# A change to a kernel

A Trainium2 kernel in Tile. Each change is traced through the code before it is run; then its result is given, and at the end why.

## The inputs

From the reference program:

~~~python
D_MODEL = 1024
BATCH = 1
SEQ = 1024
DEPTH = 1
N_MEM = 256
D_MIX = D_MODEL
ML_HEADS = 4
ML_DH = D_MIX // 2 // ML_HEADS
ML_W = ML_HEADS * ML_DH
ML_CHUNK = 64
CONV_W = 4
FX_HEADS = 8
FX_DH = (D_MIX - ML_W) // FX_HEADS
FX_W = FX_HEADS * FX_DH
Q_BLOCK = 128
X_HEADS = 4
X_DH = D_MODEL // X_HEADS
D_FF = 4 * D_MODEL
EPS = 1e-6
IN_SIZES = (2 * ML_W, ML_W, ML_W, ML_HEADS, ML_HEADS, FX_W, FX_W, FX_W, FX_HEADS)
IN_COLS = 4 * ML_W + 2 * ML_HEADS + 3 * FX_W + FX_HEADS
kernel_name = "hymba_mlstm_fox_hybrid"
_drawn_inputs = setup_inputs
def setup_inputs(seed: int = 0) -> dict:
    key = jax.random.key(seed)
    ks = jax.random.split(key, 24)
    f32 = jnp.float32
    def w(k, shape, fan_in):
        return jax.random.normal(k, shape, f32) * (fan_in ** -0.5)
    def gain(k, shape):
        return 1.0 + 0.1 * jax.random.normal(k, shape, f32)
    def small(k, shape):
        return 0.01 * jax.random.normal(k, shape, f32)
    return {
        "x": jax.random.normal(ks[0], (BATCH, SEQ, D_MODEL), f32),
        "mem": jax.random.normal(ks[1], (BATCH, N_MEM, D_MODEL), f32),
        "ln1": gain(ks[2], (DEPTH, D_MODEL)),
        "w_in": w(ks[3], (DEPTH, D_MODEL, IN_COLS), D_MODEL),
        "ml_conv_w": w(ks[4], (DEPTH, CONV_W, 2 * ML_W), CONV_W),
        "ml_conv_b": small(ks[5], (DEPTH, 2 * ML_W)),
        "ml_b_i": small(ks[6], (DEPTH, ML_HEADS)),
        "ml_b_f": 3.0 + 0.1 * jax.random.normal(ks[7], (DEPTH, ML_HEADS), f32),
        "ml_norm": gain(ks[8], (DEPTH, ML_W)),
        "fx_b_f": 3.0 + 0.1 * jax.random.normal(ks[9], (DEPTH, FX_HEADS), f32),
        "w_out": w(ks[10], (DEPTH, D_MIX, D_MODEL), D_MIX),
        "ln_x": gain(ks[11], (DEPTH, D_MODEL)),
        "ln_mem": gain(ks[12], (DEPTH, D_MODEL)),
        "w_xq": w(ks[13], (DEPTH, D_MODEL, D_MODEL), D_MODEL),
        "w_xkv": w(ks[14], (DEPTH, D_MODEL, 2 * D_MODEL), D_MODEL),
        "w_xo": w(ks[15], (DEPTH, D_MODEL, D_MODEL), D_MODEL),
        "ln2": gain(ks[16], (DEPTH, D_MODEL)),
        "w_ff1": w(ks[17], (DEPTH, D_MODEL, D_FF), D_MODEL),
        "w_ff2": w(ks[18], (DEPTH, D_FF, D_MODEL), D_FF),
        "ln_f": gain(ks[19], (D_MODEL,)),
    }
def setup_inputs(seed=0):
    import zlib
    import numpy as np
    out = dict(_drawn_inputs(seed))
    spreads = {}
    factors = {'ml_conv_b': 8.0,
     'ml_b_i': 64.0,
     'ml_b_f': 30.192,
     'fx_b_f': 31.696,
     'ln_x': 5.23,
     'ln_mem': 3.704}
    for name, (base, spread) in spreads.items():
        noise = np.random.default_rng([zlib.crc32(name.encode()), seed]).standard_normal(out[name].shape)
        drawn = base * np.exp(spread * noise) if base else spread * noise
        out[name] = __import__('jax').numpy.asarray(drawn.astype(out[name].dtype))
    for name, factor in factors.items():
        out[name] = (out[name] * factor).astype(out[name].dtype)
    return out
~~~

## The kernel

This version passes the check below. Parts that the changes do not touch are left out, as marked.

~~~python
from contextlib import ExitStack, contextmanager
import numpy as np
import concourse.bass as bass
import concourse.tile as tile
from concourse import mybir
from concourse._compat import with_exitstack
F32 = mybir.dt.float32
F32R = mybir.dt.float32r
AF = mybir.ActivationFunctionType
ALU = mybir.AluOpType
PSUM = bass.MemoryType.PSUM
DRAM = bass.MemoryType.DRAM
COMPUTE = (mybir.EngineType.PE, mybir.EngineType.Activation, mybir.EngineType.DVE, mybir.EngineType.Pool)
P = 128
T = 1024
TH = 512
D = 1024
KT = D // P
# ... lines 19 to 22 left out
XH = 4
# ... lines 24 to 35 left out
def hybrid_layer(ctx: ExitStack, tc: tile.TileContext, a: dict, out: bass.AP):
    nc = tc.nc
    v, s, g = nc.vector, nc.scalar, nc.gpsimd
    pool = ctx.enter_context(tc.tile_pool(name="sb", bufs=1))
    psum = ctx.enter_context(tc.tile_pool(name="ps", bufs=1, space=PSUM))
    dram = ctx.enter_context(tc.tile_pool(name="dr", bufs=1, space=DRAM))
    count = [0]
    def name(tag):
        count[0] += 1
        return f"{tag}_{count[0]}"
    def sb(tag, shape, bufs, dt=F32):
        return pool.tile(shape, dt, tag=tag, name=name(tag), bufs=bufs)
    def act(dt=F32R):
        return sb("act", [P, 8, TH], 7, dt)
# ... lines 50 to 53 left out
    def w4(shape=(P, 1024), dt=F32):
        t = sb("w4", [P, 1024], 5, dt)[: shape[0]]
        return t.rearrange("p (a b) -> p a b", b=shape[2]) if len(shape) == 3 else t
    def z4():
        return sb("z4", [P, T + 3], 2)
    def w2(tag, n=512, dt=F32, p=P):
        return sb("r_" + tag, [P, 512], BUFS[tag], dt)[:p, :n]
    def col(tag, n=1, bufs=3):
        return sb("c_" + tag, [P, 8], bufs)[:, :n]
# ... lines 63 to 79 left out
    load = nc.sync.dma_start
# ... lines 81 to 120 left out
    def rotate(*tags):
        spare[tags] = spare.get(tags, -1) + 1
        return w2(tags[spare[tags] % len(tags)])
# ... lines 124 to 126 left out
    def weight_load(src, n=1024):
        raw = sb("wr", [P, 1024], 2)[:, :n]
        last_raw[:] = [load(raw, src)]
        return raw
    def weight_parts(raw):
        n = raw.shape[1]
        hi = sb("wh", [P, 1024], 3, F32R)[:, :n]
        lo = sb("wl", [P, 1024], 3, F32R)[:, :n]
# ... lines 135 to 168 left out
    def square_sum(acc, x, first, by=s, add=v, tag="c"):
        sq = acc if first else w2(tag)[:, : x.shape[-1]]
# ... lines 171 to 184 left out
    def to_row(dst, cols, n, at, bank=None):
# ... lines 186 to 193 left out
    def proj(w, x, tiles, kn=KT, order=None, into=None):
# ... lines 195 to 201 left out
    at = 0
# ... lines 203 to 205 left out
    kxd = dram.tile([XH, P, 2, 2, NM], F32, name="kxd")
    vxd = dram.tile([XH, P, 2, 2, NM], F32, name="vxd")
# ... lines 208 to 210 left out
    def mem_prepare():
        acc = w2("b")
        for i in range(KT // 2):
            if i == 2:
                yield
            raw = w2("f")
            load(raw.rearrange("p (k c) -> p k c", k=2), a["mem"][:, 2 * i : 2 * i + 2])
            square_sum(acc, raw, i == 0)
            hi = w2("p", dt=F32R)
# ... lines 220 to 244 left out
    raws = [sb("wr", [P, 1024], 2) for _ in range(2)]
    wg_raw = z4()[:, : KT * 16].rearrange("p (k c) -> p k c", k=KT)
    for k in range(KT):
        if k % 2 == 0:
            c = slice(k % 4 * 256, k % 4 * 256 + 512)
            load(raws[k // 4][:, c], a["w_mv"][0, k // 4, :, c])
# ... lines 251 to 258 left out
    ws = [(sb("wh", [P, 1024], 3, F32R), sb("wl", [P, 1024], 3, F32R)) for _ in range(2)] + [(w4(dt=F32R), z4()[:, :1024].bitcast(F32R))]
    ws = [both(w, lambda z: z[:, : n * WV].rearrange("p (k c) -> p k c", k=n)) for w, n in zip(ws, (3, 3, 2))]
    tiles = [[ps_tile(t)[:, :WV] for t in ts] for ts in (("mm", "tp", "m2", "tp"), ("sc", "sc", "sc"))]
    def cut_x(hf, k, n=1):
# ... lines 263 to 269 left out
    def cut_w(k):
        w = both(ws[k // 3], lambda z: z[:, k % 3, :256])
        split(*w, raws[k // 4][:, k % 4 * 256 : k % 4 * 256 + 256])
# ... lines 273 to 275 left out
    wide = [w4() for _ in range(3)]
# ... lines 277 to 281 left out
    small = w4()
# ... lines 283 to 346 left out
    on = w4((GW, T))
# ... lines 348 to 355 left out
        for hf in range(2):
# ... lines 357 to 360 left out
        for hf in range(2):
# ... lines 362 to 365 left out
        for hf in range(2):
# ... lines 367 to 377 left out
    def gate_cols():
# ... lines 379 to 383 left out
        cut = (w4(dt=F32R)[:GW], w4(dt=F32R)[:GW])
# ... lines 385 to 400 left out
    def conv_silu(n, hi, lo):
        w = weights(a["w_in"][n])
        z = z4()
        g.memset(z[:, 0:3], 0.0)
        for _, hf, ps in proj(w, h, 1):
            v.tensor_tensor(out=z[:, 3 + hf * TH : 3 + hf * TH + TH], in0=ps, in1=row[:, hf * TH : hf * TH + TH], op=ALU.mult)
        y = z4()[:, :T]
# ... lines 408 to 416 left out
    def carried(hd, y):
# ... lines 418 to 420 left out
        kw = w2("b")
# ... lines 422 to 426 left out
        kh, kl = w2("d", dt=F32R), w2("e", dt=F32R)
# ... lines 428 to 432 left out
        c32 = w2("c", P)
        s.activation(c32, ps[:, P : 2 * P], AF.Copy)
        v.tensor_tensor(out=c32, in0=ps[:, 0:P], in1=c32, op=ALU.add)
        c2 = w2("p", 2 * P, F32R)
# ... lines 437 to 441 left out
    def carry(hd, q, y, m1, c, n_):
        e = w2("c")
# ... lines 444 to 447 left out
        num, den = w2("f"), w2("b")
# ... lines 449 to 453 left out
    def ml_head(hd, q, k, og, num1, den1):
# ... lines 455 to 458 left out
        for hf in range(2):
            nmb = w2("a")
            load(nmb, rows[hd : hd + 1, hf * TH : hf * TH + TH].broadcast_to([P, TH]))
            num = ov_()
            acc = den1 if hf else w2("b")
            last = 4 * hf + 3
            for j in range(4 * hf, last + 1):
# ... lines 466 to 470 left out
                wt = acc if j == 0 else w2("c")
# ... lines 472 to 475 left out
                wh, wl = w2("d", dt=F32R), w2("e", dt=F32R)
# ... lines 477 to 481 left out
            sq = w2("c")
# ... lines 483 to 486 left out
            else:
                nsb = w2("f")
# ... lines 489 to 504 left out
        for hf in range(2):
            fb = w2("a")
# ... lines 507 to 515 left out
            yh, yl = w2("y", dt=F32R), y.bitcast(F32R)
# ... lines 517 to 520 left out
    def fx_project(which, n):
        w = weights(a["w_in"][12 + 4 * which + n])
        for _, hf, ps in proj(w, h, 1):
            lo = w2("p")
            v.scalar_tensor_tensor(out=lo, in0=ps, scalar=1.0 if which else FXD ** -0.5, in1=row[:, hf * TH : hf * TH + TH], op0=ALU.mult, op1=ALU.mult)
            hi = w2("p", dt=F32R)
# ... lines 527 to 535 left out
    def ml_project(hd):
        qk = quarters(F32R) if hd % 2 else [w4(dt=F32R) for _ in range(4)]
# ... lines 538 to 547 left out
        og = w4()
        for _, hf, ps in proj(weights(a["w_in"][8 + hd]), h, 1):
# ... lines 550 to 560 left out
    for hd in range(MLH):
# ... lines 562 to 566 left out
    for _ in range(2):
# ... lines 568 to 582 left out
    def fx_step():
        if coming:
            dst, src = coming.pop(0)
            load(dst.bitcast(F32), src)
    masks = []
    def mask():
        while masks:
            nc.tensor.matmul(masks.pop(0), identb, causal, start=False, stop=True)
# ... lines 591 to 626 left out
    class Values:
# ... lines 628 to 636 left out
        def cut(self):
            c = slice(self.d0 * P, TH)
            cut_turn[0] += 1
            if cut_turn[0] % 3:
                self.p = w2("d", dt=F32R), w2("e", dt=F32R)
            else:
                t = w4(dt=F32R)
# ... lines 644 to 654 left out
    def fx_close(hd, hf, ov):
        if hd % 2 == 0:
            om[hf] = w2("f")
        rng = slice(hd % 2 * FXD, hd % 2 * FXD + FXD)
        t = w2("c")
        s.activation(t[0:FXD], ov[FXD:], AF.Copy)
        v.tensor_tensor(out=om[hf][rng], in0=ov[0:FXD], in1=t[0:FXD], op=ALU.add)
    def fx_store(hd, hf):
        hi, lo = w2("y", dt=F32R), om[hf].bitcast(F32R)
# ... lines 664 to 667 left out
    def score_parts():
        for hd in range(FXH):
            for hf in range(2):
# ... lines 671 to 673 left out
                else:
                    t = [w4((P, 2, TH)) for _ in range(2)]
# ... lines 676 to 682 left out
    def fv_load(hd):
        t = w4((P, 8, P), F32R)
# ... lines 685 to 688 left out
        for hd in range(FXH):
# ... lines 690 to 697 left out
    x1d = dram.tile([2, P, KT, TH], F32, name="x1d")
    def mix_load(k0, k1, hf):
        t = act().rearrange("p (e k) c -> p e k c", e=2)
        for p_ in range(2):
            load(t[:, p_, : k1 - k0].bitcast(F32), mix[hf, p_, :, k0:k1])
        return [(t[:, 0, k], t[:, 1, k]) for k in range(k1 - k0)]
    def mix_tile(k, hf):
        t = z4()[:, :T].bitcast(F32R).rearrange("p (e c) -> p e c", e=2)
        for p_ in range(2):
# ... lines 707 to 750 left out
    def out_unit(hf, n):
# ... lines 752 to 761 left out
        def sink(x, ps):
            v.tensor_tensor(out=x, in0=ps, in1=x, op=ALU.add)
            load(x1d[hf, :, n], x)
        return [a["w_out_a"][n]], run
    units = []
    for n in range(XH):
        units += [key_unit(2 * n), value_unit(n), key_unit(2 * n + 1)]
    units += [out_unit(hf, n) for hf in range(2) for n in range(KT)]
    sources = [(u, src) for u, (srcs, _) in enumerate(units) for src in srcs]
    raws_, cuts_, halves = [], {}, [0]
    def raw_load():
        n = len(raws_)
        if n < len(sources):
            src = sources[n][1]
            raw = sb("wr", [P, 1024], 2)[:, : src.shape[-1]]
            last_raw[:] = [load(raw, src)]
            raws_.append(raw)
    def cut_half():
# ... lines 780 to 782 left out
        if e == 0:
            cuts_.setdefault(sources[n][0], []).append(tuple(sb(t, [P, 1024], 3, F32R)[:, :c] for t in ("wh", "wl")))
# ... lines 785 to 796 left out
    def filler():
        for u, (srcs, run) in enumerate(units):
            now[0] = u
            cut_for(u)
            yield from run(cuts_.pop(u))
# ... lines 802 to 806 left out
    def slot(values, until):
        with in_order():
# ... lines 809 to 811 left out
            while ended:
                fx_close(*ended[0])
                hd, hf, _ = ended.pop(0)
# ... lines 815 to 820 left out
            while adds and not closing and len(adds) >= (LAG if x else 1):
                y = adds.pop(0)
# ... lines 823 to 837 left out
            while exped:
                exped.pop(0).scale()
# ... lines 840 to 848 left out
            elif stores:
                fx_store(*stores.pop(0)[:2])
# ... lines 851 to 859 left out
            if until and n < len(sources) and (e or sum(u >= now[0] for u, _ in sources[:n]) < 3):
# ... lines 861 to 885 left out
    for step in fill:
        n, e = divmod(halves[0], 2)
        if n < len(sources) and (e or sum(u >= now[0] for u, _ in sources[:n]) < 3):
# ... lines 889 to 895 left out
    for hf in range(2):
        hi, lo = act(), act()
        acc = w2("b")
        def full_sink(n, hf, ps):
            t = rotate("p", "d", "e")
            with tc.issue_after(last_raw[0].ins):
                got = load(t, x1d[hf, :, n])
# ... lines 903 to 905 left out
            v.tensor_tensor(out=t, in0=ps, in1=t, op=ALU.add)
            done = load(x1d[hf, :, n], t)
            split(hi[:, n], lo[:, n], t, vec[:, VEC["ln_x"] + n :][:, 0:1])
            square_sum(acc, t, n == 0)
            if hf == 1 and n == KT - 3:
                mix_done.append(done)
            if hf and n == 2:
                rsqrt_sums(acc0, rcol[:, 0:4], 4)
            if hf and n == 4:
                row_second(0)
        def row_second(hf):
            at = slice(hf * TH, hf * TH + TH)
            to_row(row[:, at], rcol[:, 4 * hf : 4 * hf + 4], 4, rowd[2:3, at])
        out_proj(a["w_out_b"], mix_fx[hf], hf, full_sink)
        h2.append((hi, lo))
        acc0 = acc
    def cross_head(hd, hf):
        q = []
        for kk in range(2):
            t = [rotate(*tags).bitcast(F32R) for tags in ((("b",), ("c",)), (("p",), ("a", "y")))[kk]]
            for _, _, ps in proj(weights(a["w_xq"][2 * hd + kk]), h2, 1, order=[(hf, 0)], into=ps_tile(("mm", "m2")[kk])):
                split(*t, ps, 1.0 / 16.0)
            q.append(t)
        kx, vx = w4(dt=F32R), w4(dt=F32R)
        with tc.issue_after(mix_done[0].ins):
            load(kx.bitcast(F32), kxd[hd].rearrange("p e k c -> p (e k c)"))
            load(vx.bitcast(F32), vxd[hd].rearrange("p e m c -> p (e m c)"))
        kx, vx = (t.rearrange("p (e k c) -> p e k c", e=2, k=2) for t in (kx, vx))
        vx_parts = (vx[:, 0], vx[:, 1])
        pts = [(w2("d", dt=F32R), w2("e", dt=F32R)) for _ in range(2)]
        pr = (w4() if hf and hd == XH - 1 else z4()[:, :T]).rearrange("p (i c) -> p i c", i=4)
        den, rden, mxc = col("den", 4), col("rden", 4), col("mx", 4)
        sps = [sc().rearrange("p (i c) -> p i c", i=2) for _ in range(2)]
        for i in range(4):
            sp = sps[i // 2]
            for kk in range(2):
                mm3(sp[:, i % 2], both(q[kk], lambda z: z[:, i * P : (i + 1) * P]), (kx[:, 0, kk], kx[:, 1, kk]), kk == 0, kk == 1)
            if i % 2:
                v.tensor_reduce(out=mxc[:, i - 1 : i + 1], in_=sp, axis=mybir.AxisListType.X, op=ALU.max, negate=True)
                v.tensor_tensor(out=mxc[:, i - 1 : i + 1], in0=mxc[:, i - 1 : i + 1], in1=rcol[:, 4 * hf + i - 1 : 4 * hf + i + 1], op=ALU.mult)
        for i in range(4):
            s.activation(pr[:, i], sps[i // 2][:, i % 2], AF.Exp, bias=mxc[:, i : i + 1], scale=rcol[:, 4 * hf + i : 4 * hf + i + 1], accum_out=den[:, i : i + 1])
        v.reciprocal(rden, den)
        for i in range(4):
            g.tensor_scalar(out=pr[:, i], in0=pr[:, i], scalar1=rden[:, i : i + 1], scalar2=1.0, op0=ALU.mult, op1=ALU.mult)
        yield
        for m in range(2):
            ps = tp()
            for i in range(4):
                nc.tensor.transpose(ps[:, i * P : (i + 1) * P], pr[:, i, m * P : (m + 1) * P], ident)
            split(*pts[m], ps)
        for kk in range(2):
            n = 2 * hd + kk
            ov = ov_()
            for m in range(2):
                mm3(ov, both(vx_parts, lambda z: z[:, m, kk * P : (kk + 1) * P]), pts[m], m == 0, m == 1)
            o_sink(n, hf, ov)
    x2d = dram.tile([P, KT // 2, 2, 2, TH], F32, name="x2d")
    ys, free = [{}, {}], []
    def y_next(n, hf):
        if not free:
            i = len(ys[0]) + len(ys[1])
            if i < 10:
                x = w4()
                free.extend((x[:, :TH], x[:, TH:]))
            else:
                free.append(w2("def"[(i - 10) % 3]))
        ys[hf][n] = free.pop(0)
    NB = 8
    ORDER = ("11", "t1", "t3", "t2", "21", "t4", "22")
    right = [dram.tile([7, P, 2, 2, TH], F32, name=f"right{b}") for b in range(NB - 1)]
    plain = dram.tile([4, P, 2, 2, TH], F32, name="plain")
    cycle = ("sc", "mm", "tp", "sc", "m2", "tp", "sc", "ov")
    def bank():
        turn[0] += 1
        return ps_tile(cycle[turn[0] % 8])
    def sub(out_, x, y, by=v):
        by.tensor_tensor(out=out_, in0=x, in1=y, op=ALU.subtract)
    def h_tile():
        t = act()
# ... lines 986 to 993 stand in the diff
    todo = {2 * b + k: (b, k, 4 * b + k, 4 * b + 2 + k) for b in range(NB) for k in range(2)}
    todo.update({p_ - XP: (0, 0, 2 * p_, 2 * p_ + 1) for p_ in range(XP)})
    cuts = {}
    def left_up(p_, group):
        if group == 0:
            raws[p_] = raw_pair(p_, *todo[p_][2:])
        r1, r2 = raws[p_]
        x11, x12, x21, x22 = r1[:, :TH], r1[:, TH:], r2[:, :TH], r2[:, TH:]
        hi, lo = (sb(t, [P, 1024], 3, F32R) for t in ("wh", "wl"))
        if group < 2:
            split(hi, lo, (r1, r2)[group])
        else:
# ... lines 1006 to 1012 stand in the diff
            s3 = thirds[p_] = w2("e") if p_ > 1 else x11
            sub(s3, x11, x21, by)
            by.tensor_tensor(out=x21, in0=x21, in1=x22, op=ALU.add)
            sub(x22, x22, s3, by)
            sub(x12, x12, x22, by)
        for e in range(2):
            cuts[p_, ((1, 2), (5, 6), (3, 7))[group][e]] = both((hi, lo), lambda t: t[:, e * TH : e * TH + TH].rearrange("p (k c) -> p k c", k=4))
        if group == 2:
            del raws[p_]
    raws, thirds = {}, {}
    RIGHTS = {1: "11", 2: "21", 5: "t1", 6: "t2", 3: "22", 7: "t3", 4: "t4"}
    NP = 2 * NB
    both_of = lambda p_, order=RIGHTS: [(q_, i) for i in order for q_ in (p_, p_ + 1)]
    xo_jobs = [(p_, i) for p_ in (-4, -3) for i in (1, 2, 5)] + both_of(-XP, (6, 3, 7, 4)) + both_of(2 - XP, (1, 2, 5, 6, 7, 4, 3))
    jobs = xo_jobs + both_of(0)
    for p_ in range(2, NP - 1):
        jobs += [(p_, i) for i in (1, 5, 6, 2)] + ([(p_ - 1, 4)] if p_ > 2 else []) + [(p_, 3), (p_, 7)]
    jobs += [(NP - 1, 1), (NP - 1, 6), (NP - 2, 4)] + [(NP - 1, i) for i in (5, 7, 2, 3, 4)]
    GROUP = {1: 0, 2: 0, 5: 1, 6: 1, 7: 2, 3: 2}
    first = {}
    for at, (p_, i) in enumerate(jobs):
        if i in GROUP:
            first.setdefault((p_, GROUP[i]), at)
    prep = sorted(first, key=first.get)
    LEAD = 5
    def prepare(at):
        while prep and first[prep[0]] <= at + LEAD:
            left_up(*prep.pop(0))
    def cut_h(c, hf, ks=range(4)):
        k0 = 4 if c in ("21", "22", "t4") else 0
        for k in ks:
            ins = split(H[c][0][:, k], H[c][1][:, k], ys[hf][k0 + k])
        return ins
    O = {}
    od = {c: dram.tile([4, P, TH], F32, name="od_" + c) for c in ("11", "12", "21", "22", "t1", "t2")}
    def o_cut(c, k, x):
        if k == 0:
            O[c] = h_tile()
        split(O[c][0][:, k], O[c][1][:, k], x)
    def o_sink(n, hf, ov):
        k = n % 4
        o = w2("f")
        s.activation(o, ov, AF.Copy)
        load(od[f"{n // 4 + 1}{hf + 1}"][k], o)
# ... lines 1057 to 1071 stand in the diff
            load(t, od[of][k])
        return c, k, x, y
    def o_late_cut(c, k, x, y):
        sub(x, x, y, g)
        o_cut(c, k, x)
    accs = [w2("b") for _ in range(2)]
    inv = gcol.rearrange("p a b -> p (a b)")[:, :8]
    def norm_factors(hf):
        ps = bank()
        sum_cols(ps[:, 0:4], accs[hf], 4)
        c = slice(4 * hf, 4 * hf + 4)
        v.tensor_scalar(out=inv[:, c], in0=ps[:, 0:4], scalar1=1.0 / D, scalar2=EPS, op0=ALU.mult, op1=ALU.add)
        for _ in range(2):
            v.tensor_tensor(out=inv[:, c], in0=inv[:, c], in1=rcol[:, c], op=ALU.mult)
    summed = [0, 0]
    def x2_done(n, hf):
        t = ys[hf][n]
        load(x2d[:, n // 2, n % 2, hf], t)
        square_sum(accs[hf], t, summed[hf] == 0, add=g if summed[hf] % 2 else v, tag="p")
        summed[hf] += 1
        v.scalar_tensor_tensor(out=t, in0=t, scalar=vec[:, VEC["ln2"] + n : VEC["ln2"] + n + 1], in1=row[:, hf * TH : hf * TH + TH], op0=ALU.mult, op1=ALU.mult)
    xo_banks = ["mm", "m2", "sc", "sc", "sc", "tp", "mm", "m2", "tp", "ov", "sc", "sc"]
# ... lines 1094 to 1103 stand in the diff
            at_ = {1: "a", 2: "a", 5: "c", 3: "c", 6: "b", 7: "b", 4: "b"}[i]
            if i in (1, 5, 6):
                setattr(self, at_, ps_tile(xo_banks.pop(0)))
            ps = getattr(self, at_)
            for k in range(4):
                mm3(ps, both(l, lambda t: t[:, k]), both(r, lambda t: t[:, k]), i in (1, 5, 6) and k == 0, k == 3, True)
            if i == 1:
                p1 = w2("p")
                s.activation(p1, ps, AF.Copy)
                for n_, hf in ((n + 1, 1), (n, 1), (n + 1, 0)):
                    g.tensor_tensor(out=ys[hf][n_], in0=p1, in1=ys[hf][n_], op=ALU.add)
                return
            n_, hf = {2: (n, 0), 5: (n + 1, 1), 6: (n, 1), 3: (n, 1), 7: (n + 1, 1), 4: (n + 1, 0)}[i]
            y = ys[hf][n_]
            v.tensor_tensor(out=y, in0=ps, in1=y, op=ALU.add)
            if i not in (5, 6):
                x2_done(n_, hf)
    outs = {}
    def out_job(at):
        prepare(at)
        p_, i = jobs[at]
        if p_ not in outs:
            outs[p_] = OutPair(p_)
        outs[p_].run(i, cuts.pop((p_, i)))
    def second(k):
        sub(ys[0][k], ys[1][4 + k], ys[0][k], g)
        cut_h("t2", 0, (k,))
    def third(k):
        sub(ys[1][k], ys[1][4 + k], ys[1][k], g)
        cut_h("t3", 1, (k,))
    def fourth(k):
        sub(ys[0][4 + k], ys[0][4 + k], ys[0][k], g)
        cut_h("t4", 0, (k,))
# ... lines 1137 to 1142 stand in the diff
                for at in range(LAST):
                    out_job(at)
            for _ in steps:
                pass
            if hf == 0 and hd < 2:
                (row_second(1) if hd else rsqrt_sums(acc0, rcol[:, 4:8], 4))
    order_late = [(c, k) for c in ("t3", "t4") for k in range(4)]
    for at in range(LAST, NX):
        out_job(at)
        if 4 <= at < 12:
            o_late_cut(*o_late(*order_late[at - 4]))
        p_, i = jobs[at]
        if p_ == -1:
            if i == 1:
                H["11"] = h_tile()
                cut_h("11", 0)
            elif i == 2:
                H["t1"] = h_tile()
                for k in range(4):
                    sub(ys[0][k], ys[1][k], ys[0][k], g)
                    cut_h("t1", 0, (k,))
            elif i == 5:
                H["21"] = h_tile()
                cut_h("21", 0, (0, 2))
            elif i == 4:
                cut_h("21", 0, (1, 3))
    H.update({c: h_tile() for c in ("t2", "22", "t3", "t4")})
    rest = [lambda k=k: second(k) for k in range(4)] + [lambda k=k: cut_h("22", 1, (k,)) for k in range(4)] + [lambda k=k: third(k) for k in range(4)] + [lambda k=k: fourth(k) for k in range(4)]
    def squared(x, y):
        s.activation(x, y, AF.Relu)
        s.activation(x, x, AF.Square)
    unused = []
    class Pair:
        def __init__(self, p_):
            self.p_ = p_
            self.u, self.t = {}, {}
        def add(self, out_, ps, x):
            v.tensor_tensor(out=out_, in0=ps, in1=x, op=ALU.add)
        def run(self, i, l):
            r = H[RIGHTS[i]]
            at_ = {1: "a", 2: "a", 5: "c", 3: "c", 6: "b", 7: "b", 4: "b"}[i]
            if i in (1, 5, 6):
                setattr(self, at_, bank())
            ps = getattr(self, at_)
            for k in range(4):
                mm3(ps, both(l, lambda t: t[:, k]), both(r, lambda t: t[:, k]), i in (1, 5, 6) and k == 0, k == 3, True)
            u = self.u
            if i == 1:
                self.p1 = w2("p") if self.p_ > 1 else row[:, TH * (self.p_ % 2) :][:, :TH]
                s.activation(self.p1, ps, AF.Copy)
            elif i == 2:
                u["11"] = rotate("a", "y") if self.p_ > 1 else w2("p")
                squared(u["11"], ps)
            elif i == 5:
                if self.p_ == NP - 1:
                    u["22"] = unused.pop()
                else:
                    t = w4()
                    u["22"], self.t1 = t[:, :TH], t[:, TH:]
                    if self.p_ == NP - 2:
                        unused.append(self.t1)
                self.add(u["22"], ps, self.p1)
            elif i in (6, 3):
                if "12" not in u:
                    u["12"] = w2("f")
                    self.add(u["12"], ps, self.p1)
                else:
                    self.add(u["12"], ps, u["12"])
                    squared(u["12"], u["12"])
            elif i == 7:
                self.add(u["22"], ps, u["22"])
                squared(u["22"], u["22"])
            elif i == 4:
                u["21"] = self.p1
                self.add(u["21"], ps, u["21"])
                squared(u["21"], u["21"])
    def put(dst, x):
        hi = w2("d", dt=F32R)
        split(hi, x.bitcast(F32R), x)
        load(dst[0], hi.bitcast(F32))
        load(dst[1], x)
    def put_right(b, k, pair, last):
        u, t1, t = pair.u, pair.t1, pair.t
        u11, u12, u22 = (u[c] for c in ("11", "12", "22"))
        to = lambda c: [right[b][ORDER.index(c), :, p_, k] for p_ in range(2)]
        def one():
            sub(t1, u12, u11)
            load(to("11")[1], u11)
        def two():
            x = w4()
            t[2], t[4] = x[:, :TH], x[:, TH:]
            sub(t[2], u22, t1)
            sub(u12, u22, u12, g)
            load(to("t1")[1], t1)
        def four():
            sub(t[4], t[2], u["21"])
# ... lines 1239 to 1245 left out
    after = [None]
    def left(src):
        q = sb("wr", [P, 1024], 2)
        after[0] = load(q, src)
        q = q.rearrange("p (q c) -> p q c", q=4)
        q21, q11, q12, q22 = (q[:, i] for i in range(4))
        sums = z4()[:, :1024].rearrange("p (q c) -> p q c", q=4)
# ... lines 1253 to 1255 left out
        hq, lq = (w4(dt=F32R)[:, :768].rearrange("p (q c) -> p q c", q=3) for _ in range(2))
        split(hq, lq, q[:, 1:])
        hs, ls = (sb(t, [P, 1024], 3, F32R).rearrange("p (q c) -> p q c", q=4) for t in ("wh", "wl"))
# ... lines 1259 to 1262 left out
    held = []
    def stretch(n):
        x = x2d[:, n // 2, n % 2].rearrange("p h c -> p (h c)")
        if not held:
            held.append(w4())
            load(held[0], x)
        else:
            t = held.pop()
# ... lines 1271 to 1275 left out
    for at, (p_, i) in enumerate(jobs[NX:]):
        prepare(NX + at)
        for _ in range(2):
            if rest and at:
                rest.pop(0)()
        if at in (3, 6):
# ... lines 1282 to 1284 left out
        if at > 31 and at % 8 in (0, 7) and stretches:
            stretch(stretches[0])
            if at % 8 == 7:
                stretches.pop(0)
        if at == len(jobs) - NX - 3:
            lefts = left(a["w_ff2q"][0, 0])
        for _ in range(2 if len(later) > 5 else 1):
            if later:
                later.pop(0)()
        pair = pairs.setdefault(p_, Pair(p_))
        pair.run(i, cuts.pop((p_, i)))
# ... lines 1296 to 1316 left out
    def split_whole():
        while whole:
            hi, lo = whole.pop(0)
# ... lines 1320 to 1336 left out
        for i, hf in ((0, 1), (1, 0)):
            g.tensor_tensor(out=x[:, i, hf], in0=x[:, i, hf], in1=x[:, 1, 1], op=op)
    for at, (b, m) in enumerate(steps):
# ... lines 1340 to 1355 left out
        held = {}
        for i, of, y, op in ((1, 1, x22, ALU.add), (5, 5, x22, ALU.add), (7, 7, x22, ALU.add), (6, 6, x22, ALU.add), (2, 1, x11, ALU.add), (4, 5, x21, ALU.subtract), (3, 7, x12, ALU.subtract)):
# ... lines 1358 to 1373 left out
    def last_weights(i):
# ... lines 1375 to 1377 left out
        else:
            w[i] = w4(dt=F32R), w4(dt=F32R)
# ... lines 1380 to 1410 left out
    def part(at, hf, c0, c1):
# ... lines 1412 to 1414 left out
        acc = w2("b")
# ... lines 1416 to 1432 left out
    with in_order():
        part(1, 1, 0, 256)
        part(2, 1, 256, TH)
        for _ in ending:
# ... lines 1437 to 1485 left out
~~~

## The check

Each version is built for the chip and then run in the instruction-level simulator with its race detector on. The run must end, and the outputs must be finite and agree with the reference within bounds. A version can fail by a data race, a semaphore race, a deadlock, NaN or inf, wrong values, a read of memory that it has not written, or a refusal by the build. The simulator fills memory that was never written with NaN and refuses most reads of bytes that still belong to an earlier tile. Tile gives a tile its slot at its first write; tiles of one tag take their slots in the order in which the code first writes them, while other ready work may be reordered; a deadlock over slots is found when the kernel is built.

## Change 1, to the kernel above

~~~diff
--- before.py
+++ after.py
@@ -986,8 +986,9 @@
         return t[:, 0:4], t[:, 4:8]
     H = {}
     XP = XH
+    halves_of = lambda x: (x[:, :TH], x[:, TH:])
     def raw_pair(p_, n0, n1):
-        raws = [z4()[:, :1024] if p_ % 2 == 0 and p_ >= 0 or p_ % 2 and p_ < 0 else sb("wr", [P, 1024], 2) for _ in range(2)]
+        raws = [sb("wr", [P, 1024], 2) if p_ % 2 else z4()[:, :1024] for _ in range(2)]
         for raw, n in zip(raws, (n0, n1)):
             load(raw, a["w_ff1" if p_ >= 0 else "w_xo"][n])
         return raws
@@ -1006,7 +1007,7 @@
             for c, x in ((slice(0, TH), x12), (slice(TH, 2 * TH), thirds.pop(p_))):
                 split(hi[:, c], lo[:, c], x)
         if group == 0:
-            h22, l22 = (w2(t, dt=F32R) for t in ("bc" if p_ > 1 else "cc" if p_ % 2 else "ay"))
+            h22, l22 = halves_of(w4(dt=F32R)) if p_ == -XP else (w2(t, dt=F32R) for t in ("bc" if p_ > 1 else "cc" if p_ % 2 else "ay"))
             split(h22, l22, x22)
             cuts[p_, 4] = both((h22, l22), lambda t: t.rearrange("p (k c) -> p k c", k=4))
             by = g
@@ -1057,15 +1058,18 @@
         if hf == 0:
             o_cut("21" if n > 3 else "11", k, o)
             return
-        w = w4()
-        old, new = w[:, :TH], w[:, TH:]
-        load(old, od["t1" if n > 3 else "11"][k])
+        if k % 2 == 0:
+            olds[:] = halves_of(w4())
+            for e in range(2):
+                load(olds[e], od["t1" if n > 3 else "11"][k + e])
+        new = olds[k % 2]
         c = "t2" if n > 3 else "t1"
         if n > 3:
             o_cut("22", k, o)
-        sub(new, o, old)
+        sub(new, o, new)
         load(od[c][k], new)
         o_cut(c, k, new)
+    olds = []
     def o_late(c, k):
         x, y = w2("d"), w2("e")
         for t, of in ((x, {"t3": "22", "t4": "21"}[c]), (y, {"t3": "12", "t4": "t2"}[c])):
@@ -1094,10 +1098,9 @@
     class OutPair:
         def __init__(self, p_):
             self.n = todo[p_][2]
-            for n in (self.n, self.n + 1):
-                for hf in range(2):
-                    y_next(n, hf)
-                    load(ys[hf][n], x1d[hf, :, n])
+            for k, hf in ((0, 0), (1, 1), (0, 1), (1, 0)):
+                y_next(self.n + k, hf)
+                load(ys[hf][self.n + k], x1d[hf, :, self.n + k])
         def run(self, i, l):
             n = self.n
             r = O[RIGHTS[i]]
@@ -1137,6 +1140,8 @@
     NX, LAST = len(xo_jobs), 4
     for hf in range(2):
         for hd in range(XH):
+            if hf and hd == XH - 1:
+                left_up(*prep.pop(0))
             steps = cross_head(hd, hf)
             next(steps)
             if hf and hd == XH - 1:
~~~

### Trace

1. The diff, hunk by hunk.
   - `raw_pair`: negative pairs swap memory. Even ones (-4, -2) now take two `z4` tiles, odd ones (-3, -1) two `wr` tiles. `halves_of` is new.
   - `left_up` group 0: for `p_ == -XP` (-4), `h22, l22` move from tags `a`/`y` to the halves of one `w4(dt=F32R)`.
   - `o_sink`, hf 1: one `w4` serves two values of `k`, held in `olds`; `sub` works in place on the loaded half.
   - `OutPair.__init__`: the order of the four `y_next` calls changes to (0,0), (1,1), (0,1), (1,0).
   - Main loop: `left_up(*prep.pop(0))` runs before `cross_head(3, 1)`.

2. Raw buffers: which tiles do the pairs take? p_ = -4: z4, -3: wr, -2: z4, -1: wr, 0: z4, 1: wr. The sequence alternates across zero. The `w_xo` and `w_ff1` choice by sign is unaltered. In `cross_head(3, 1)`, `pr` uses `w4`, not `z4`, so that head does not ask for a third z4 while pair -4 holds two. Head (2,1) does use z4, but its code is finished before the early `left_up`. `z4` closes there.

3. Early `left_up`: which entry is popped? `xo_jobs` begins (-4,1), (-4,2), (-4,5), (-3,1), (-3,2), (-3,5), then `both_of(-4, (6,3,7,4))`: (-4,6), (-3,6), (-4,3), (-3,3), (-4,7), (-3,7), (-4,4), (-3,4). The indices are 0 to 13, and pair -2/-1 starts at 14. `first` has (-4, 0) at 0, the smallest, so it is popped first. It takes one `wh`/`wl` of three; the head's own weights can turn over the other two. Names: `halves_of` and `olds` are bound before their first calls.

4. In-place `sub(new, o, new)`: out = o - old, with `new = olds[k % 2]`. For n=4, k=0, the tile is made and rows `od["t1"][0]` and `[1]` are loaded into the halves; k=1 uses the second half. Are both rows already written? For n>3 the source is `od["t1"]`, stored by n=0..3 of hf 1, which are earlier calls; for n<4 it is `od["11"]`, from hf 0. Every half is loaded before use, and the arithmetic equals the old form.

5. `OutPair`: does the new order leave any y unassigned? The pairs (k, hf) cover all four. Each is loaded from `x1d[hf, :, n]` with matching indices. This is only a new assignment of the y buffers, `w4` halves for i < 10 and `w2` tiles after that, so it closes.

6. `w4` slots. `w4` is `sb("w4", [P, 1024], 5, dt)`: five slots, and the F32R tiles share the tag. First writes near the last head, in code order:
   - W0: `h22/l22` of pair -4, from the early `left_up`.
   - W1, W2: `kx`, `vx` of `cross_head(3, 1)`.
   - W3: `pr`, since `hf and hd == XH - 1`.
   - After `next(steps)`, `for at in range(LAST): out_job(at)` with LAST = 4 runs jobs 0..3: (-4,1), (-4,2), (-4,5), (-3,1). Job 0 makes `OutPair(-4)`: `y_next` at i=0 and i=2 each take a `w4`, W4 and W5. Job 3 makes `OutPair(-3)`: i=4 and i=6, W6 and W7.
   - The rest of the head: `o_sink(6, 1, ...)` has k = 2, even, so `olds[:] = halves_of(w4())` takes W8.

7. Which of these are released before W8 must be written?
   - `kx`: its last use is in the score matmuls, before the yield. Released.
   - `pr`: read by transposes after the yield, needing no w4. `vx`: read by the `ov` matmuls for kk 0 and 1; the copy to `o = w2("f")` that frees the bank needs no w4 either. Both can be released, which lets W5, W6 and W7 in.
   - W4..W7 hold ys for n = 0..3 in both halves. They are read later by `cut_h("11", 0)`, `cut_h("t1", ...)`, `second`, `third` and `fourth`, all from job (-1,1) on. They stay live.
   - W0 holds `cuts[-4, 4]`, popped at job index 12, (-4,4). It stays live until those matmuls finish.
   So W0, W4, W5, W6 and W7 fill all five slots, and W8 is a sixth.

8. Can job (-4,4) run without W8? Its right side is `O[RIGHTS[4]]` = `O["t4"]`. That is built by `o_late("t4", k)`, which loads x from `od["21"]` and y from `od["t2"]`, for k = 0..3. `od["t2"][2]` and `[3]` are stored by `load(od[c][k], new)` in `o_sink` for n = 6 and 7, hf 1, and `new` is a half of W8. The dependency is through data, so reordering ready work cannot break it:
   W8 write -> needs a slot -> W0 release -> matmuls of (-4,4) -> O["t4"] -> od["t2"][2] -> W8.
   The other four holders cannot help: their readers start at job index 15, and `x2_done` on pair -4's (1,0) itself needs (-4,4).

9. Might W8 be written before W7, taking a slot first? Tiles of one tag are first written in code order, and W6, W7 precede W8 because job 3 is traced before the head resumes. Could W0 be taken after W8? It is the earliest of the group, and even under `prepare(0)` it would precede job 0.

10. Does the same count hold together for the older code? There `h22/l22` sat in `a`/`y`, so at n=6 only the four ys tiles were long-lived and the fifth slot served `o_sink`'s tile. The fifth ys tile comes at job 14, with the sinks done. The old count is exactly 5 and the new one is 6, so the disagreement is the change itself. Halving the number of `olds` tiles does not matter: one is still needed at k = 2.

11. Weighing. The raw swap, the in-place subtraction and the y order show no fault in the printed lines. The w4 cycle follows from printed lines alone, on every schedule, and is met when the kernel is built. The forecast is a deadlock over the `w4` slots, before any value is computed.

Verdict before the run: it deadlocks (chance of passing: 4 in 100).

### Result

The version deadlocked.

~~~text
DeadlockException: Deadlock detected!
Tile wr_1667_8857 (needed by I-8859, InstDMACopy from kernel.py::993) is waiting for a slot of tag 'wr' of pool 'sb' (bufs=2); all of that tag's slots are held by wr_1613_8543, wr_1666_8856.
Tile w4_1636_8671 (needed by I-8672, InstDMACopy from kernel.py::1064) is waiting for a slot of tag 'w4' of pool 'sb' (bufs=5); all of that tag's slots are held by w4_1586_8411, w4_1621_8563, w4_1622_8566, w4_1628_8623, w4_1629_8626.
Tile wh_1639_8696 (needed by I-8698, InstActivation from kernel.py::97) is waiting for a slot of tag 'wh' of pool 'sb' (bufs=3); all of that tag's slots are held by wh_1611_8539, wh_1619_8559, wh_1626_8617.
Tile r_f_1689_8991 (needed by I-8992, InstDMACopy from kernel.py::1103) is waiting for a slot of tag 'r_f' of pool 'sb' (bufs=2); all of that tag's slots are held by r_f_1635_8668, r_f_1638_8687.
Tile z4_1709_9166 (needed by I-9168, InstDMACopy from kernel.py::993) is waiting for a slot of tag 'z4' of pool 'sb' (bufs=2); all of that tag's slots are held by z4_1657_8815, z4_1658_8816.
Tile act_1695_9017 (needed by I-9018, InstActivation from kernel.py::97) is waiting for a slot of tag 'act' of pool 'sb' (bufs=7); all of that tag's slots are held by act_1387_7387, act_1453_7724, act_1515_8048, act_1578_8379, act_1579_8384, act_1644_8725, act_1656_8812.
Tile r_d_1685_8969 (needed by I-8970, InstDMACopy from kernel.py::1103) is waiting for a slot of tag 'r_d' of pool 'sb' (bufs=2); all of that tag's slots are held by r_d_1673_8890, r_d_1676_8915.
If the tiles on a line above must be live at the same time, raise bufs= for their tag or give some of them another tag.
  line 1486, in kernel: with tile.TileContext(nc, schedule_with_timeline_sim=True) as tc:
~~~

## Trying a fix

Steps 6 to 8 found it: `w4_1636_8671`, wanted at line 1064, is W8; `w4_1586_8411` is W0, and 1621, 1622, 1628 and 1629 are W4 to W7. The `n == 6` tile needs memory outside `w4`; pair -4's `z4` raws have already been cut there.

~~~diff
--- before.py
+++ after.py
@@ -1060,5 +1060,5 @@
             return
         if k % 2 == 0:
-            olds[:] = halves_of(w4())
+            olds[:] = halves_of(z4()[:, :T] if n == 6 else w4())
             for e in range(2):
                 load(olds[e], od["t1" if n > 3 else "11"][k + e])
~~~

W0 and W4 to W7 fit five slots; the next `w4` comes at job 14, after job 12 frees W0. Both `z4` raws of pair -4 are cut before the sink, and pair -2 takes `z4` only from `prepare(9)`, so no cycle closes over `z4`. The remaining message lines look downstream of line 1064. The risk is a later fault, hidden so far, from the swapped raws or the new y halves; a pass is likelier than not. Chance of passing: 77 in 100.

The patched version passed the check.

The pass confirms that the `n == 6` tile was the one too many in `w4`, and that no later deadlock was hidden behind it; nothing was run on a chip. The patch cures the fault and keeps `LAST`, the early `left_up` and the raw swap. It gives up some independence: that tile now shares two `z4` slots with the raws of pairs -4 and -2. Neither the raw swap nor the y order was tested alone.

## Why change 1 failed

The rule that decides it stands under "The check": a tile takes its slot at its first write, in code order within a tag, and a deadlock over slots is found when the kernel is built.

Before the change `h22, l22` of pair -4 sat in the tags `a` and `y`, so the four `ys` tiles left one of the five `w4` slots to the sink's tile.

On a chip. The build stops while the instructions are being ordered, so no program exists and nothing reaches a chip.

The trace in hindsight. Steps 6 to 8 decided it.

Step 8 is false where it says of the four `ys` tiles "their readers start at job index 15". The `i == 1` branch reads those of pair -4 at job 0 and those of pair -3 at job 3, and job 1, (-4, 2), adds to one of them and passes it to `x2_done`. What begins at index 15 is the `cut_h` reads, which keep the tiles live, so the cycle stands.

Recounted and right: `(-4,4)` at index 12, pair -2 from index 14, and a peak of five in the old code. The result settles the order doubt of step 9, since both tiles of `OutPair(-3)` hold slots ahead of the waiting tile. The pass of the patched version bears out step 11 on the raw swap, the in-place subtraction and the y order, as far as the check goes.

To carry over. When a change moves a long-lived tile to a tag that other long-lived tiles share, list that tag's first writes in code order and check, for each one beyond `bufs`, whether some holder can still be released without it. If every holder's last use depends, through data (DRAM tiles included) or through slots, on the waiting tile or on one behind it in the tag, the build deadlocks.
